# A change to a kernel

A Trainium2 kernel in raw Bass. Each change is traced through the code before it is run; then its result is given, and at the end why.

## The inputs

From the reference program:

~~~python
D_MODEL = 1024
BATCH = 1
SEQ = 512
DEPTH = 1
HEAD_DIM = 64
A_Q_HEADS = 8
A_KV_HEADS = 2
A_GROUP = A_Q_HEADS // A_KV_HEADS
B_GROUPS = ((128, 1), (512, 4), (2048, 16))
B_HEADS_PER_GROUP = 4
B_HEADS = B_HEADS_PER_GROUP * len(B_GROUPS)
GRID_W = 64
ROPE_THETA = 10000.0
Q_BLOCK = 128
N_EXPERTS = 16
EXPERT_FF = 1024
EC_CAPACITY_FACTOR = 2
NORM_EPS = 1e-6
NEG_INF = -1e30
A_Q_W = A_Q_HEADS * HEAD_DIM
A_KV_W = A_KV_HEADS * HEAD_DIM
B_W = B_HEADS * HEAD_DIM
B_OUT_W = B_HEADS_PER_GROUP * HEAD_DIM
N_IN = A_Q_W + 2 * A_KV_W + 3 * B_W + 2 * D_MODEL
kernel_name = "hybrid_gqa2drope_dilated_alibi_ecmoe"
_drawn_inputs = setup_inputs
def setup_inputs(seed: int = 0) -> dict:
    key = jax.random.key(seed)
    ks = jax.random.split(key, 16)
    f32 = jnp.float32
    nrm = lambda k, shape, fan_in: jax.random.normal(k, shape, f32) * (fan_in ** -0.5)
    gain = lambda k, shape: 1.0 + 0.02 * jax.random.normal(k, shape, f32)
    return {
        "x": jax.random.normal(ks[0], (BATCH, SEQ, D_MODEL), f32),
        "norm1_g": gain(ks[1], (DEPTH, D_MODEL)),
        "w_in": nrm(ks[2], (DEPTH, D_MODEL, N_IN), D_MODEL),
        "b_gates": 0.1 * jax.random.normal(ks[3], (DEPTH, 2 * D_MODEL), f32),
        "q_norm_g": gain(ks[4], (DEPTH, HEAD_DIM)),
        "k_norm_g": gain(ks[5], (DEPTH, HEAD_DIM)),
        "w_o_a": nrm(ks[6], (DEPTH, A_Q_W, D_MODEL), A_Q_W),
        "w_o_b": nrm(ks[7], (DEPTH, B_OUT_W, D_MODEL), B_OUT_W),
        "w_out": nrm(ks[8], (DEPTH, D_MODEL, D_MODEL), D_MODEL),
        "norm2_g": gain(ks[9], (DEPTH, D_MODEL)),
        "w_router": nrm(ks[10], (DEPTH, D_MODEL, N_EXPERTS), D_MODEL),
        "w_gate": nrm(ks[11], (DEPTH, N_EXPERTS, D_MODEL, EXPERT_FF), D_MODEL),
        "w_up": nrm(ks[12], (DEPTH, N_EXPERTS, D_MODEL, EXPERT_FF), D_MODEL),
        "w_down": nrm(ks[13], (DEPTH, N_EXPERTS, EXPERT_FF, D_MODEL), EXPERT_FF),
        "normf_g": gain(ks[14], (D_MODEL,)),
    }
def setup_inputs(seed=0):
    import zlib
    import numpy as np
    out = dict(_drawn_inputs(seed))
    spreads = {}
    factors = {'norm1_g': 7.175,
     'b_gates': 7.675,
     'q_norm_g': 8.0,
     'k_norm_g': 8.0,
     'norm2_g': 3.278,
     'normf_g': 2.876}
    for name, (base, spread) in spreads.items():
        noise = np.random.default_rng([zlib.crc32(name.encode()), seed]).standard_normal(out[name].shape)
        drawn = base * np.exp(spread * noise) if base else spread * noise
        out[name] = __import__('jax').numpy.asarray(drawn.astype(out[name].dtype))
    for name, factor in factors.items():
        out[name] = (out[name] * factor).astype(out[name].dtype)
    return out
~~~

## The kernel

This version passes the check below. Parts that the changes do not touch are left out, as marked.

~~~python
import math
from contextlib import ExitStack
import numpy as np
import concourse.bass as bass
from concourse import mybir
ALU = mybir.AluOpType
ACT = mybir.ActivationFunctionType
F32 = mybir.dt.float32
F32R = mybir.dt.float32r
AX = mybir.AxisListType.X
P = 128
SEQ = 512
D = 1024
NT = SEQ // P
KC = D // P
HD = 64
# ... lines 17 to 22 left out
NE = 16
FF = 1024
CAP = 2 * SEQ // NE
# ... lines 26 to 33 left out
COL_BK = COL_BQ + B_W
COL_BV = COL_BK + B_W
COL_GA = COL_BV + B_W
# ... lines 37 to 44 stand in the diff
def strips_in_order():
    out = [("a", i) for i in range((A_Q_W + 2 * A_KV_W) // P)]
    out += [("v", i) for i in (4, 5, 0, 1, 2, 3)]
# ... lines 48 to 51 left out
    return out + [("out", i) for i in range(D // P)]
def encoder_block(nc, x, norm1_g, w_in, b_gates, q_norm_g, k_norm_g, w_o_a, w_o_b, w_out, norm2_g,
# ... lines 54 to 60 left out
    x_t = x[0].rearrange("(i c) d -> i c d", c=NT)
# ... lines 62 to 64 left out
    def sb(name, shape, kib, dt=F32):
        return nc.alloc_sbuf_tensor_at(name, [P] + shape, dt, offset=base + int(kib * KIB))
# ... lines 67 to 107 left out
    x2 = sb("x2", [NT, D], 80)
    out_hi = sb("out_hi", [HALF_OUT, KC, P], W0, F32R)
    out_lo = sb("out_lo", [HALF_OUT, KC, P], W0 + 16, F32R)
    squares2 = sb("squares2", [D], 105.5)
    h2T = sb("h2T", [2, KC, P], 96)
# ... lines 113 to 119 stand in the diff
    w_rt = sb("w_rt", [KC, NE], 110.5)
    w_rt_wide = sb("w_rt_wide", [KC, 32], W0 + 28)
    four_parts = sb("four_parts", [2, P], W0 + 29)
    four_sum = sb("four_sum", [NE], W0 + 30)
    best = sb("best", [CAP], 101)
    left = sb("left", [2, SEQ // 2], 98)
    other = sb("other", [CAP], 100)
# ... lines 127 to 130 left out
    same_row = sb("same_row", [2, NE, NT], 103)
    above = sb("above", [2, NE, NT], 105.5)
    within = sb("within", [2, NE, NT], 106, F32R)
    rank = sb("rank", [2, NE, NT], 106.5)
    HALF = KC // 2
    PART = HALF // 2
    wide_slot = [sb(f"wslot{i}", [HALF * D], kib) for i, kib in
# ... lines 138 to 147 stand in the diff
    actT = sb("actT", [2, NT, P], 60)
    xinT = sb("xinT", [KC, 2 * CAP], 96)
    pick = sb("pick", [NT, 2, CAP], 100, F32R)
# ... lines 151 to 157 stand in the diff
    gf = sb("gf", [D], 100)
    ones_row = sb("ones_row", [P], 111)
    fin = sb("fin", [NT, D], W0)
# ... lines 161 to 164 left out
    ssq, rstd = small[:, 32:36], small[:, 36:40]
# ... lines 166 to 171 left out
    with ExitStack() as ctx:
        def sem(name):
            return ctx.enter_context(nc.semaphore(name))
        psum = ctx.enter_context(nc.psum_tensor("psum", [P, 8, 512], F32))
        bank = [psum[:, i, :] for i in range(8)]
# ... lines 177 to 185 left out
        g1_in = sem("g1_in")
        g1_spread = sem("g1_spread")
# ... lines 188 to 194 stand in the diff
        w_hi_done = sem("w_hi_done")
        neg_half_set = sem("neg_half_set")
# ... lines 197 to 203 left out
        proj_done = sem("proj_done")
# ... lines 205 to 227 left out
        silu_half = sem("silu_half")
        m_hi_done = sem("m_hi_done")
        m_lo_done = sem("m_lo_done")
        w_slot_in = [sem(f"w_slot_in{i}") for i in range(SLOTS + len(ONCE))]
        w_slot_used = [sem(f"w_slot_used{i}") for i in range(SLOTS + len(ONCE))]
# ... lines 233 to 237 left out
        sumsq2 = sem("sumsq2")
        ssq2_summed = sem("ssq2_summed")
        rstd2 = sem("rstd2")
        xn_hi_done = sem("xn_hi_done")
        xn_lo_done = sem("xn_lo_done")
        x2_turned = sem("x2_turned")
# ... lines 244 to 250 left out
        logits_done = sem("logits_done")
# ... lines 252 to 255 left out
        aff_hi_done = sem("aff_hi_done")
        aff_lo_done = sem("aff_lo_done")
        eight_taken = sem("eight_taken")
        least_done = sem("least_done")
# ... lines 260 to 266 stand in the diff
        gathered = sem("gathered")
        xin_read = sem("xin_read")
# ... lines 269 to 272 left out
        sig_done = sem("sig_done")
        act_done = sem("act_done")
        act_turned = sem("act_turned")
# ... lines 276 to 281 stand in the diff
        y_hi_done = sem("y_hi_done")
        y_lo_done = sem("y_lo_done")
        scattered = sem("scattered")
        added = sem("added")
# ... lines 286 to 292 left out
        groups = [("tok", kind, i, c) for kind, i in (("a", 0), ("a", 2), ("v", 4), ("v", 0)) for c in range(NT)]
# ... lines 294 to 302 left out
        NA = A_HEADS * NT
        RES0 = g_at[("res", 0, 0)]
        N_COL = 2 * NG * 2
        N_TOK = 4 * NT
# ... lines 307 to 328 left out
        def tile_summed(eng, c, p=None):
            if p is None:
                p = 2 if c == NT - 1 else 1
            eng.wait_ge(proj_read_dve, N_COL + g_at[("res", p, c)] - RES0 + 1)
        HALVES = [(w, h, e) for e in range(2) for h in range(2) for w in (w_gate, w_up)]
        HALVES += [(w_down, h, e) for e in range(2) for h in range(2)]
        PAIRS = NE // 2
# ... lines 336 to 349 left out
        def wait_part_used(eng, m):
            eng.wait_ge(w_slot_used[place_of(m)], turn_of(m) + 1)
# ... lines 352 to 378 left out
        OUT_PIECES = [(0, 0), (0, 1), (1, 0), (1, 1), (3, 1), (3, 0), (2, 0), (2, 1)]
        def sum_of(c, f):
# ... lines 381 to 387 stand in the diff
            return 2 * p + f + 2
        def wait_split(eng, n):
# ... lines 390 to 400 left out
        def wait_used(eng, n):
            kind, i = strips[n][0:2]
            if kind in "av":
                eng.wait_ge(proj_done, g_at[("tok", kind, (i >= 2) * 2 if kind == "a" else (i >= 4) * 4, NT - 1)] + 1)
            elif kind in "qk":
                eng.wait_ge(proj_done, g_at[("col",) + strips[n]] + 1)
            elif kind == "wo":
                eng.wait_ge(branch_done, 2 * (i + 1))
            else:
                eng.wait_ge(proj_done, g_at[("gate", i, int(kind == "gb"))] + 1)
        block = ctx.enter_context(nc.Block())
        @block.sync
        def _(sp):
            def load_x(c):
                sp.dma_start(x_in[:, c, :], x_t[:, c, :]).then_inc(x_tile_in[c], 16)
            def load_strip(n):
# ... lines 417 to 436 left out
                sp.dma_start(raw, w_in_k[:, :, col:col + P]).then_inc(done, 16)
# ... lines 438 to 441 left out
            def load_part(m):
                n = PART * D
                place = place_of(m)
                wait_place_free(sp, m)
                sp.dma_start(wslot[place][:, :, :].rearrange("p k n -> p (k n)"),
                             rows_of(m // 2)[:, n * (m % 2):n * (m % 2) + n]).then_inc(w_slot_in[place], 16)
            def load_half(half):
# ... lines 449 to 452 left out
                wait_place_free(sp, 2 * half)
                wait_place_free(sp, 2 * half + 1)
                place = place_of(2 * half)
                sp.dma_start(wide_slot[place // 2][:, :], rows_of(half)).then_inc(w_slot_in[place], 16)
            load_x(0)
            for n in range(len(strips)):
# ... lines 459 to 462 left out
                if strips[n] == ("wo", 2):
                    sp.wait_ge(pv_done, OA + OB)
                    load_part(0)
                    load_part(2)
# ... lines 467 to 473 stand in the diff
            load_half(2)
            sp.wait_ge(m_lo_done, KC)
            load_part(6)
            load_part(8)
# ... lines 478 to 487 stand in the diff
                if (c, f) in GAINED:
                    sp.wait_ge(fin_act_done, GAINED.index((c, f)) + 1)
                else:
                    sp.wait_ge(fin_done, FINISHED.index((c, f)) + 1)
                sp.dma_start(out_t[:, c, cols], fin[:, c, cols]).then_inc(out_written, 16)
            sp.wait_ge(out_written, 16 * 2 * NT)
        @block.gpsimd
        def _(pool):
            pool.memset(neg_half, -0.5).then_inc(neg_half_set, 1)
            pool.memset(aff_wide[:, :, NE:2 * NE], 0.0).then_inc(masks_set, 1)
            pool.wait_ge(neg_half_set, 1)
            def power(sums, into, n, width, counted, done, first):
                pool.tensor_scalar(into, sums, 1.0 / width, EPS, ALU.mult, ALU.add).then_inc(counted, 1)
                pool.wait_ge(counted, first + 1)
                pool.tensor_tensor(into, into, neg_half[:, 0:n], ALU.pow).then_inc(done, 1)
            def power_of_means(c, i):
                first, second = (ssq_half[:, 2 * c + f:2 * c + f + 1] for f in range(2))
                pool.wait_ge(ssq3, 2 * i + 2)
                pool.tensor_scalar(rstd[:, c:c + 1], second, first, EPS, ALU.add, ALU.add).then_inc(ssq3_summed, 1)
                pool.wait_ge(ssq3_summed, i + 1)
                pool.tensor_tensor(rstd[:, c:c + 1], rstd[:, c:c + 1], neg_half[:, 0:1], ALU.pow).then_inc(rstd3, 1)
# ... lines 509 to 517 left out
            for c in range(NT):
                pool.wait_ge(sumsq2, c + 1)
                if c == NT - 1:
                    pool.wait_ge(sumsq2, NT + 1)
                    pool.tensor_tensor(ssq[:, c:c + 1], ssq[:, c:c + 1], ssq_half[:, 0:1], ALU.add)\
                        .then_inc(ssq2_summed, 1)
                    pool.wait_ge(ssq2_summed, 1)
                power(ssq[:, c:c + 1], rstd[:, c:c + 1], 1, D, ms_done, rstd2, NT + c)
            pool.wait_ge(logits_done, NT)
            pool.memset(all_rows[:, :].bitcast(F32), 1.0).then_inc(masks_set, 1)
            pool.memset(later[:, 0:1].bitcast(F32), 0.0).then_inc(masks_set, 1)
# ... lines 529 to 537 stand in the diff
            for i, c in enumerate(SUM_TILES):
                power_of_means(c, i)
        @block.scalar
        def _(act_):
            act_.dma_start(ident[:, :], identity).then_inc(ident_in, 16)
            act_.dma_start(g1_row[0:1, :], norm1_g).then_inc(g1_in, 16)
            def square_x(c):
                act_.wait_ge(x_tile_in[c], 16)
# ... lines 546 to 549 left out
            def high_hT(c):
                act_.wait_ge(x_turned, c + 1)
                act_.activation(hT_hi[:, :, P * c:P * c + P], turned_two[c % 2], ACT.Copy).then_inc(hT_hi_done, 1)
            def split_hi(n):
# ... lines 554 to 561 left out
                act_.activation(hi, raw, ACT.Copy).then_inc(w_hi_done, 1)
# ... lines 563 to 585 left out
            def read_tok(kind, p, c):
                n = g_at[("tok", kind, p, c)]
                src = bank[bank_of[n]][:, 0:P * (2 if (kind, p) in (("a", 0), ("v", 4)) else 4)]
# ... lines 589 to 598 left out
            def read_turned(c):
                for b in range(3):
                    n = 3 * c + b
                    act_.wait_ge(a_turned, n + 1)
                    src = tp[n % 4][:, :].rearrange("p (h i) -> p h i", i=P)
# ... lines 604 to 623 left out
            def soft_exp(u, width, src):
                act_.wait_ge(nmax_done, u + 1)
                wait_probs_free(act_, u)
                act_.activation(probs_of(u)[:, 0:width], src, ACT.Exp, bias=column(nmax, u),
                                scale=1.0 if u < NA else -1.0,
# ... lines 629 to 644 left out
            def high_col(g, hh):
                _, kind, grp, hp = col_groups[g]
                act_.wait_ge(proj_done, N_TOK + g + 1)
                src = bank[bank_of[N_TOK + g]]
                half = slice(HD * hh, HD * hh + HD)
                other = slice(HD - HD * hh, 2 * HD - HD * hh)
                if kind == "q":
                    last = act_.activation(q_of(hp, hh, grp)[half, :], src[half, :], ACT.Copy,
                                           scale=SCALE / SLOPES[2 * hp + hh])
# ... lines 654 to 713 left out
            for j in range(KC):
# ... lines 715 to 729 left out
                act_.activation(mT_hi[:, j, :], m_a[:, :], ACT.Copy).then_inc(m_hi_done, 1)
            for n in range(len(strips) - RING, len(strips)):
                split_hi(n)
            def square_x2(n, c, p, cols, into):
                tile_summed(act_, c, p)
                if n:
                    act_.wait_ge(sumsq2, n)
                act_.activation(squares2[:, cols], x2[:, c, cols], ACT.Square, accum_out=into).then_inc(sumsq2, 1)
# ... lines 738 to 741 left out
            def square_rest(c):
                square_x2(c + 1, c, None, slice(D - 2 * P, D), ssq_half[:, 0:1])
            def read_h2(c):
                act_.wait_ge(x2_turned, c + 1)
                if c >= 2:
                    act_.wait_ge(logits_done, c - 1)
                act_.activation(h2T[:, c % 2, 0:HALF, :],
                                tp[2 * (c % 2)][:, :].rearrange("p (k i) -> p k i", i=P), ACT.Copy)\
                    .then_inc(h2T_act_done, 1)
            def route_exp(c):
                act_.wait_ge(smax_done, c + 1)
# ... lines 753 to 762 stand in the diff
                                ACT.Copy).then_inc(four_parts_read, 1)
            def read_two(c):
                read_four_parts()
            for step, c in ((square_tile, 0), (square_tile, 1), (read_h2, 0), (read_h2, 1), (high_xn, 0),
                            (read_two, 0), (high_xn, 1), (square_tile, 2), (route_exp, 0), (read_h2, 2), (route_exp, 1),
# ... lines 768 to 786 stand in the diff
                    act_.wait_ge(sum_lo_done, 1)
                act_.activation(sum_hi[SUM_TILES.index(c)][:, :], x2[:, c, :], ACT.Copy).then_inc(sum_hi_done, 1)
            def read_first_xin(n):
                act_.wait_ge(gathered, n + 1)
                act_.activation(xin_next[:, 2 * P * n:2 * P * n + 2 * P], bank[6 + n][:, 0:2 * P], ACT.Copy)\
                    .then_inc(xin_read, 1)
            def read_xin(p, f):
                act_.wait_ge(gathered, xin_count(p, f))
                act_.wait_ge(xin_turned, xin_count(p, f) - 2)
                act_.activation(xin_of[f][:, :], bank[6 + f][:, :], ACT.Copy).then_inc(xin_read, 1)
            def sigmoid(i):
# ... lines 798 to 804 stand in the diff
                                bank[2 * (i % 2)][:, :].rearrange("p (k i) -> p k i", i=P),
                                ACT.Copy).then_inc(actT_done, 1)
            def high_y(p, e):
                wait_part_used(act_, part_at(p, w_down, 1, e, HALF - 1))
                if p and e == 0:
                    act_.wait_ge(added, 8 * p)
                for f in range(2):
                    act_.activation(y_hi[CAP * e:CAP * e + CAP, SEQ * f:SEQ * f + SEQ],
                                    bank[4 + e][CAP * f:CAP * f + CAP, :], ACT.Copy).then_inc(y_hi_done, 1)
# ... lines 814 to 816 left out
            for p in range(PAIRS):
                if p == PAIRS - 1:
                    act_.wait_ge(give_turned, PAIRS)
                    act_.dma_start(gf[0:1, :], normf_g).then_inc(gf_in, 16)
                    act_.activation(ident_r[:, :], ident[:, :], ACT.Copy).then_inc(ident_r_done, 1)
# ... lines 822 to 824 left out
                    for f in range(2):
                        act_.activation(gf[:, SEQ * f:SEQ * f + SEQ], bank[2 + f][:, :], ACT.Copy).then_inc(gf_done, 1)
# ... lines 827 to 852 left out
        def _(pe):
# ... lines 854 to 876 left out
            def res_steps(p, c, k0, k1, parts_done=None):
# ... lines 878 to 884 left out
                for k in range(k0, k1):
                    if parts_done is not None:
                        pe.wait_ge(parts_done, k + 1)
                    mm = split_product(bank[bank_of[n]][:, 0:width * P], k, KC, [t[:, k, cols] for t in (mT_hi, mT_lo)],
# ... lines 889 to 891 left out
            def tok_group(kind, i, c):
# ... lines 893 to 896 left out
                for k in range(KC):
                    mm = split_product(bank[bank_of[n]][:, 0:P * width], k, KC, [t[:, k, cols] for t in (hT_hi, hT_lo)],
                                       [w[:, :, k, :] for w in parts])
                mm.then_inc(proj_done, 1)
            def col_steps(group, n0, k0, k1):
# ... lines 902 to 905 left out
                for k in range(k0, k1):
                    mm = split_product(bank[bank_of[n]], k, KC, [w[:, k, :] for w in parts_of(n0)[1:]],
# ... lines 908 to 915 left out
            def turn_a(c):
                pe.wait_ge(a_parts, c + 1)
                for b in range(3):
# ... lines 919 to 921 left out
                    for i in range(4):
                        src = q_parts[:, c % 2, 4 * b + i, :, :] if b < 2 else \
# ... lines 924 to 927 left out
            def first_group(c):
                s = at[("a", 0)]
                n, cols = g_at[("tok", "a", 0, c)], slice(P * c, P * c + P)
                into = bank[bank_of[n]][:, 0:2 * P]
# ... lines 932 to 946 left out
                for k in range(KC):
                    mm = pe.matmul(into, hT_lo[:, k, cols], first_hi[:, :, k, :], start=False, stop=(k == KC - 1))
# ... lines 949 to 953 left out
            for f in range(2):
                mm = pe.matmul(bank[2 + f][:, :], ones[0:1, :], g1_row[0:1, SEQ * f:SEQ * f + SEQ],
# ... lines 956 to 1009 left out
            def values_a(i):
# ... lines 1011 to 1014 left out
                for k in range(NT):
                    for hh in range(2):
                        mm = pe.matmul(tp[2][HD * hh:HD * hh + HD, :], vA[:, k, HD * kv:HD * kv + HD],
                                       pT[:, hh, k, :], start=(k == 0), stop=(k == NT - 1))
                mm.then_inc(pv_done, 1)
            def values_b(hp):
# ... lines 1021 to 1027 left out
                for g in range(1, NG):
                    for c in range(NT):
                        for hh in range(2):
                            v0 = HD * (g * B_HPG + 2 * hp + hh)
                            cols = slice(P * c, P * c + P)
                            mm = pe.matmul(tp[2][HD * hh:HD * hh + HD, cols], vB[:, c, v0:v0 + HD],
# ... lines 1034 to 1088 left out
            for j in range(KC):
# ... lines 1090 to 1098 left out
                for b, (k0, k1) in enumerate(((0, OA), (OA, OA + OB))):
                    for k in range(k0, k1):
                        mm = split_product(tp[2 * (j % 2) + b][:, :], k - k0, k1 - k0,
# ... lines 1102 to 1113 left out
            def route(c, k0=0, k1=KC):
# ... lines 1115 to 1118 left out
                for k in range(k0, k1):
                    mm = pe.matmul(bank[logit_bank[c]][:, 0:NE], h2T[:, c % 2, k, :], w_rt[:, k, :],
# ... lines 1121 to 1123 left out
            def route_two():
# ... lines 1125 to 1127 left out
                for k in range(KC):
                    j = k % 4
                    mm = pe.matmul(bank[logit_bank[1]][32 * j:32 * j + 32, P:3 * P], w_rt_wide[:, k, :],
# ... lines 1131 to 1176 left out
            pe.transpose(bank[2][:, 0:NE], least_row[0:NE, :], ident[0:NE, 0:NE]).then_inc(route_turned, 1)
# ... lines 1178 to 1181 left out
            pe.matmul(bank[1][:, 0:2 * NE], later[:, :], within[:, :, :, NT - 1], start=True, stop=False,
                      skip_group_check=True)
            pe.matmul(bank[1][:, NE:2 * NE], all_rows[:, :], within[:, 0, :, NT - 1], start=False, stop=True,
                      skip_group_check=True).then_inc(route_turned, 1)
            def gather_slots(p, into):
                pe.wait_ge(pick_done, NT + p)
                if p:
                    pe.wait_ge(act_done, 2 * p - 1)
# ... lines 1190 to 1196 stand in the diff
                cols = slice(2 * P * n, 2 * P * n + 2 * P)
                for part in (xn_hi, xn_lo):
                    mm = pe.matmul(bank[6 + n][:, 0:2 * P], pick[:, c, :, :], part[:, c, cols],
                                   start=(c == 0 and part is xn_hi), stop=(c == NT - 1 and part is xn_lo))
                if c == NT - 1:
                    mm.then_inc(gathered, 1)
# ... lines 1203 to 1208 left out
            def gather(p, f):
                if p >= 2:
                    pe.wait_ge(added, 8 * (p - 1))
                if p == 0:
                    pe.wait_ge(xin_read, 2)
                    pe.wait_ge(xn_lo_pool, 3)
                cols = slice(SEQ * f, SEQ * f + SEQ)
                for c in range(NT):
                    for part in (xn_hi, xn_lo):
                        mm = pe.matmul(bank[6 + f][:, :], pick[:, c, :, :], part[:, c, cols],
                                       start=(c == 0 and part is xn_hi), stop=(c == NT - 1 and part is xn_lo))
                mm.then_inc(gathered, 1)
# ... lines 1221 to 1231 left out
            def gate_up(p, e, between):
                for h in range(2):
# ... lines 1234 to 1246 left out
                    for step, (n, k) in enumerate(steps):
# ... lines 1248 to 1252 left out
                        for f in range(2):
                            mm = pe.matmul(bank[2 * e + n][CAP * f:CAP * f + CAP, :],
# ... lines 1255 to 1260 left out
            def turn_act(i):
                pe.wait_ge(act_done, i + 1)
                for k in range(NT):
                    part = act[:, i % 2, :].rearrange("p (i k) -> p k i", k=NT)[:, k, :]
                    t = pe.transpose(bank[2 * (i % 2)][:, P * k:P * k + P], part, ident[:, :])
                t.then_inc(act_turned, 1)
            def down(p, e, between):
                pe.wait_ge(actT_done, 2 * p + e + 1)
                if p:
                    pe.wait_ge(y_lo_done, 4 * (p - 1) + 2 * e + 2)
                    if p < PAIRS - 1 or e == 0:
                        pe.wait_ge(added, 8 * p)
                elif e == 0:
                    pe.wait_ge(give_done, 1)
                else:
                    pe.wait_ge(slot_aff_done, 4)
                for h in range(2):
                    for k in range(HALF):
# ... lines 1279 to 1281 left out
                        for f in range(2):
                            mm = pe.matmul(bank[4 + e][CAP * f:CAP * f + CAP, :],
# ... lines 1284 to 1286 left out
                        if k % PART == PART - 1:
                            mm.then_inc(w_slot_used[place_of(m)], 1)
                        between(HALF * h + k)
            def scatter(p, tiles):
                pe.wait_ge(give_done, p + 1)
                pe.wait_ge(y_lo_done, 4 * p + 4)
                for c in tiles:
                    for f in range(2):
                        if c >= 2:
                            pe.wait_ge(added, 8 * p + 2 * (c - 2) + f + 1)
                        elif c and p + 1 < PAIRS:
                            pe.wait_ge(xin_done, xin_count(p + 1, f))
                        for part in (y_hi, y_lo):
                            mm = pe.matmul(bank[added_bank(c, f)][:, :], give[:, p % 2, P * c:P * c + P],
                                           part[:, SEQ * f:SEQ * f + SEQ], start=(part is y_hi), stop=(part is y_lo))
# ... lines 1302 to 1308 stand in the diff
            for c in range(NT - 1):
                gather_first(c, 1)
# ... lines 1311 to 1330 left out
            def spread_gf():
                pe.wait_ge(gf_in, 16)
                pe.wait_ge(ones_row_set, 1)
                pe.wait_ge(give_done, PAIRS)
                for f in range(2):
                    mm = pe.matmul(bank[2 + f][:, :], ones_row[0:1, :], gf[0:1, SEQ * f:SEQ * f + SEQ],
                                   start=True, stop=True)
                mm.then_inc(gf_spread, 1)
# ... lines 1339 to 1425 left out
        def _(dve):
            steps = [0]
            def settle(ins):
                ins.then_inc(dve_step, 1)
                steps[0] += 1
                dve.wait_ge(dve_step, steps[0])
# ... lines 1432 to 1459 left out
            for n, g in enumerate((gq, gk)):
# ... lines 1461 to 1463 left out
                for b in range(2):
                    dst = rope_t[:, n, 1, :, :].rearrange("p c (a b i) -> p c a b i", a=2, b=2)[:, :, :, b, :]
                    src = rope_in[:, 1, :, :].rearrange("p c (a b i) -> p c a b i", a=2, b=2)[:, :, :, b, :]
# ... lines 1467 to 1521 left out
            def low_col(g, hh):
                _, kind, grp, hp = col_groups[g]
                dve.wait_ge(col_hi_done, 2 * g + hh + 1)
                src = bank[bank_of[N_TOK + g]]
                half = slice(HD * hh, HD * hh + HD)
# ... lines 1527 to 1590 left out
            for j in range(KC):
# ... lines 1592 to 1609 left out
                dve.tensor_tensor(m_a[:, :], m_a[:, :], m_b[:, :], ALU.add).then_inc(merged, 1)
# ... lines 1611 to 1613 left out
                dve.tensor_tensor(mT_lo[:, j, :], m_a[:, :], mT_hi[:, j, :].bitcast(F32), ALU.subtract)\
                    .then_inc(m_lo_done, 1)
            for n in range(len(strips) - RING, len(strips)):
                split_lo(n)
            def add_residual(p, c):
# ... lines 1619 to 1625 stand in the diff
            def read_h2(c, n=None, k0=HALF, k1=KC):
                dve.wait_ge(x2_turned, c + 1 if n is None else n)
                if c >= 2 and k0 == HALF:
                    dve.wait_ge(logits_done, c - 1)
                dve.tensor_copy(h2T[:, c % 2, k0:k1, :],
                                tp[2 * (c % 2) + 1][:, P * (k0 - HALF):P * (k1 - HALF)]
                                .rearrange("p (k i) -> p k i", i=P)).then_inc(h2T_dve_done, 1)
            def route_max(c):
                dve.wait_ge(logits_done, c + 1)
                settle(dve.tensor_reduce(smax[:, c:c + 1], bank[logit_bank[c]][:, 0:NE], AX, ALU.max, negate=True))
                dve.wait_ge(rstd2, c + 1)
                dve.tensor_scalar(logit[:, c, :], bank[logit_bank[c]][:, 0:NE], smax[:, c:c + 1], rstd[:, c:c + 1],
                                  ALU.add, ALU.mult).then_inc(smax_done, 1)
            def route_norm(c):
                dve.wait_ge(sexp_done, c + 1)
                settle(dve.reciprocal(sinv[:, c:c + 1], ssum[:, c:c + 1]))
                dve.tensor_scalar(aff[:, c, :], logit[:, c, :], sinv[:, c:c + 1], None, ALU.mult)\
                    .then_inc(aff_done, 1)
# ... lines 1644 to 1653 stand in the diff
                                     ALU.mult))
            for c in range(NT):
                add_residual(0, c)
            dve.memset(w_rt_wide[:, :, NE:32], 0.0).then_inc(w_rt_gap_set, 1)
            dve.tensor_reduce(four_sum[:, :], ident[:, :].rearrange("p (j e) -> p e j", j=4)[:, 0:NE, :], AX, ALU.add)\
                .then_inc(four_sum_set, 1)
            dve.tensor_copy(w_rt_wide[:, :, 0:NE], w_rt[:, :, :]).then_inc(w_rt_scaled, 1)
# ... lines 1661 to 1699 left out
            dve.tensor_copy(least_row[0:NE, :], least[0:NE, :].to_broadcast([NE, P])).then_inc(least_done, 1)
# ... lines 1701 to 1707 left out
            dve.tensor_tensor_scan(flat[2], flat[0], flat[1], 0.0, ALU.mult, ALU.add).then_inc(within_done, 1)
# ... lines 1709 to 1718 left out
            def make_pick(p, tiles=range(NT)):
                part = slice(tiles[0], tiles[-1] + 1)
                wide = [P, len(tiles), 2, CAP]
                place = slot_id[:, :].unsqueeze(1).unsqueeze(1).to_broadcast(wide)
                own = pos[:, part, 2 * p:2 * p + 2].unsqueeze(3).to_broadcast(wide)
                if p:
                    dve.wait_ge(give_turned, p)
# ... lines 1726 to 1732 stand in the diff
                    .then_inc(xin_done, 1)
            def read_turned_xin(p, f):
                dve.wait_ge(xin_turned, xin_count(p, f))
                gain = g2_rows[:, HALF * f:HALF * f + HALF].unsqueeze(2).to_broadcast([P, HALF, P])
                dve.tensor_tensor(xinT[:, HALF * f:HALF * f + HALF, :],
                                  bank[6 + f][:, :].rearrange("p (k i) -> p k i", i=P), gain, ALU.mult)\
                    .then_inc(xin_done, 1)
            def read_slots(p, src):
# ... lines 1741 to 1761 stand in the diff
                    dve.wait_ge(y_hi_done, 4 * p + 2 * e + f + 1)
                    rows, cols = slice(CAP * e, CAP * e + CAP), slice(SEQ * f, SEQ * f + SEQ)
                    dve.tensor_tensor(y_lo[rows, cols], bank[4 + e][CAP * f:CAP * f + CAP, :],
                                      y_hi[rows, cols].bitcast(F32), ALU.subtract).then_inc(y_lo_done, 1)
            def add(p, tiles=range(NT)):
# ... lines 1767 to 1781 stand in the diff
                if p:
                    add(p - 1, (0, 1))
                if p == PAIRS - 1:
                    add(p - 1, (2, 3))
                if 0 < p < PAIRS - 1:
# ... lines 1787 to 1808 left out
            def gain(c, f):
                cols = slice(SEQ * f, SEQ * f + SEQ)
                wait_sum(dve, c, f)
                dve.tensor_tensor(fin[:, c, cols], sum_of(c, f), gf[:, cols], ALU.mult).then_inc(gained, 1)
# ... lines 1813 to 1824 left out
def shape_constants():
    f = np.float32
    token = NT * np.arange(P)[:, None] + np.arange(NT)[None, :]
    half = HD // 2
# ... lines 1829 to 1863 left out
~~~

## The check

Each version is built for the chip and then run in the instruction-level simulator with its race detector on. The run must end, and the outputs must be finite and agree with the reference within bounds. A version can fail by a data race, a semaphore race, a deadlock, NaN or inf, wrong values, a read of memory that it has not written, or a refusal by the build. The simulator fills memory that was never written with NaN and refuses most reads of bytes that still belong to an earlier tile.

## Change 1, to the kernel above

~~~diff
--- before.py
+++ after.py
@@ -37,8 +37,8 @@
 COL_GB = COL_GA + D
 RING = 4
 SLOTS = 16
-FIRST_PARTED, LAST_PARTED = range(8, 14), range(92, 96)
-ONCE = (16, 7)
+FIRST_PARTED, LAST_PARTED = range(8, 15), range(92, 96)
+ONCE = (16, 7, 18, 19)
 HALF_OUT = D // P // 2
 SCALE = HD ** -0.5
 SLOPES = [2.0 ** (-8.0 * (i + 1) / B_HEADS) for i in range(B_HEADS)]
@@ -113,7 +113,7 @@
     LANES = 32 + NE
     aff_wide = sb("aff_wide", [NT, 32], 111)
     aff = aff_wide[:, :, 0:NE]
-    aff_parts = sb("aff_parts", [NT, NE, 2], 110.5, F32R)
+    aff_parts = sb("aff_parts", [NT, NE // 2, 3, 2], 110.25, F32R)
     pos = sb("pos", [NT, NE], 109.75)
     slot_id = sb("slot_id", [CAP], 110)
     logit = sb("logit", [NT, NE], 110.25)
@@ -138,10 +138,9 @@
                  enumerate((W0 + 32, 0, 16, W0 + 48, 32, 64, W0 + 64, W0 + 80))]
     wslot = [wide[:, PART * D * i:PART * D * (i + 1)].rearrange("p (k n) -> p k n", n=D)
              for wide in wide_slot for i in range(2)]
-    wslot += [sb(f"wslot_once{i}", [PART, D], 48 + 8 * i) for i in range(2)]
+    wslot += [sb(f"wslot_once{i}", [PART, D], kib) for i, kib in enumerate((48, 56, 80, 88))]
     xn_hi = sb("xn_hi", [NT, D], W0, F32R)
     xn_lo = sb("xn_lo", [NT, D], W0 + 16, F32R)
-    xn_raw = [sb(f"xn_raw{i}", [SEQ], kib) for i, kib in enumerate((107.5, 96))]
     y_hi = sb("y_hi", [D], 48, F32R)
     y_lo = sb("y_lo", [D], 52, F32R)
     give = sb("give", [2, SEQ], 56, F32R)
@@ -151,7 +150,8 @@
     act = sb("act", [2, SEQ], 105.5)
     xin_next = sb("xin_next", [SEQ], 102)
     xin_of = (xin_next, act[:, 0, :])
-    slot_aff = sb("slot_aff", [2, 2], 109.5)
+    slot_vals = sb("slot_vals", [2, 2, 3], 109.5)
+    slot_fac = sb("slot_fac", [2, 2], 109.5625)
     sum_hi = [sb(f"sum_hi{i}", [D], kib, F32R) for i, kib in enumerate((W0, W0 + 4, W0 + 8, 80))]
     sum_lo = [sb(f"sum_lo{i}", [D], kib, F32R) for i, kib in enumerate((W0 + 16, W0 + 20, W0 + 24, 84))]
     ident_r = sb("ident_r", [P], W0 + 28, F32R)
@@ -188,7 +188,6 @@
         rope_parts_in = sem("rope_parts_in")
         gains_in = sem("gains_in")
         x_tile_in = [sem(f"x_tile_in{c}") for c in range(NT)]
-        x_again_in = [sem(f"x_again_in{c}") for c in range(NT)]
         dist_in = sem("dist_in")
         w_raw_in = [sem(f"w_raw_in{i}") for i in range(RING + 2)]
         w_split = sem("w_split")
@@ -260,7 +259,6 @@
         masks_set = sem("masks_set")
         later_done = sem("later_done")
         within_done = sem("within_done")
-        xn_copied = sem("xn_copied")
         xn_lo_pool = sem("xn_lo_pool")
         pos_done = sem("pos_done")
         pick_done = sem("pick_done")
@@ -276,6 +274,7 @@
         actT_done = sem("actT_done")
         slots_gathered = sem("slots_gathered")
         slot_aff_done = sem("slot_aff_done")
+        slot_fac_done = sem("slot_fac_done")
         ident_r_done = sem("ident_r_done")
         sum_hi_done = sem("sum_hi_done")
         sum_lo_done = sem("sum_lo_done")
@@ -381,7 +380,7 @@
             return bank[SUM_BANKS[c] + f]
         def wait_sum(eng, c, f):
             eng.wait_ge(scattered, 8 * (PAIRS - 1) + LAST_PIECES.index((c, f)) + 1)
-        LOW_BY_POOL = [(3, 0), (2, 1), (3, 1)]
+        LOW_BY_POOL = [(2, 1), (3, 0), (3, 1)]
         def added_bank(c, f):
             return 4 + 2 * (c % 2) + f
         def xin_count(p, f):
@@ -467,7 +466,7 @@
                 if strips[n] == ("out", D // P - 1):
                     sp.wait_ge(branch_done, 2 * KC)
                     for c in range(NT):
-                        sp.dma_start(x2[:, c, :], x_t[:, c, :]).then_inc(x_again_in[c], 16)
+                        sp.dma_start(x2[:, c, :], x_t[:, c, :]).then_inc(x_tile_in[c], 16)
                     sp.wait_ge(proj_done, g_at[("gate", KC - 1, 1)] + 1)
                     load_part(1)
                     load_part(3)
@@ -478,10 +477,19 @@
             wait_split(sp, len(strips) - 1)
             load_part(9)
             load_part(10)
+            sp.wait_ge(sumsq2, 2)
+            sp.wait_ge(x2_turned, 2)
+            sp.wait_ge(xn_lo_done, 4)
+            load_part(18)
             sp.wait_ge(proj_done, len(groups))
             for m in (7, 11, 12, 13, 14, 15, 16, 17):
                 load_part(m)
-            for half in range(9, len(HALVES) * PAIRS):
+            sp.wait_ge(sumsq2, NT + 1)
+            sp.wait_ge(x2_turned, NT + 1)
+            sp.wait_ge(xn_lo_done, 5)
+            sp.wait_ge(xn_lo_pool, len(LOW_BY_POOL))
+            load_part(19)
+            for half in range(10, len(HALVES) * PAIRS):
                 load_half(half)
             for n, (c, f) in enumerate(OUT_PIECES):
                 cols = slice(SEQ * f, SEQ * f + SEQ)
@@ -529,9 +537,11 @@
             pool.memset(same_row[:, :, :, 0], 0.0).then_inc(masks_set, 1)
             pool.memset(same_row[:, :, :, 1:NT], 1.0).then_inc(masks_set, 1)
             for n, (c, h) in enumerate(LOW_BY_POOL):
-                pool.wait_ge(xn_copied, n + 1)
+                pool.wait_ge(xn_hi_done, c + 1)
                 cols = slice(SEQ * h, SEQ * h + SEQ)
-                pool.tensor_tensor(xn_lo[:, c, cols], xn_raw[n % 2][:, :], xn_hi[:, c, cols].bitcast(F32),
+                pool.tensor_tensor(xn_lo[:, c, cols].rearrange("p (k i) -> p k i", k=HALF),
+                                   x2[:, c, cols].rearrange("p (i k) -> p k i", k=HALF),
+                                   xn_hi[:, c, cols].rearrange("p (k i) -> p k i", k=HALF).bitcast(F32),
                                    ALU.subtract).then_inc(xn_lo_pool, 1)
             pool.wait_ge(aff_lo_done, 1)
             pool.memset(ones_row[0:1, :], 1.0).then_inc(ones_row_set, 1)
@@ -753,10 +763,10 @@
                 act_.activation(logit[:, c, :], logit[:, c, :], ACT.Exp,
                                 accum_out=ssum[:, c:c + 1]).then_inc(sexp_done, 1)
             def high_xn(c):
-                act_.wait_ge(rstd2, c + 1)
+                tile_summed(act_, c)
                 act_.activation(xn_hi[:, c, :].rearrange("p (h k i) -> p h k i", h=2, k=HALF),
-                                x2[:, c, :].rearrange("p (h i k) -> p h k i", h=2, k=HALF), ACT.Copy,
-                                scale=rstd[:, c:c + 1]).then_inc(xn_hi_done, 1)
+                                x2[:, c, :].rearrange("p (h i k) -> p h k i", h=2, k=HALF), ACT.Copy)\
+                    .then_inc(xn_hi_done, 1)
             def read_four_parts():
                 act_.wait_ge(four_parts_done, 1)
                 act_.activation(four_parts[:, :, :].rearrange("p c i -> p (c i)"), bank[logit_bank[1]][:, P:3 * P],
@@ -768,19 +778,11 @@
                             (high_xn, 2), (read_h2, 3), (square_most, 3), (route_exp, 2), (square_rest, 3),
                             (route_exp, 3), (high_xn, 3)):
                 step(c)
-            act_.wait_ge(proj_done, len(groups))
-            for n, (c, h) in enumerate(LOW_BY_POOL):
-                cols = slice(SEQ * h, SEQ * h + SEQ)
-                if n == 0:
-                    act_.wait_ge(sumsq2, NT + 1)
-                    act_.wait_ge(logits_done, NT)
-                if n >= 2:
-                    act_.wait_ge(xn_lo_pool, n - 1)
-                act_.activation(xn_raw[n % 2][:, :].rearrange("p (k i) -> p k i", k=HALF),
-                                x2[:, c, cols].rearrange("p (i k) -> p k i", k=HALF), ACT.Copy,
-                                scale=rstd[:, c:c + 1]).then_inc(xn_copied, 1)
             act_.wait_ge(aff_done, NT)
-            act_.activation(aff_parts[:, :, :, 0], aff[:, :, :], ACT.Copy).then_inc(aff_hi_done, 1)
+            act_.activation(aff_parts[:, :, :, 0:2, 0], aff[:, :, :].rearrange("p c (q e) -> p c q e", e=2), ACT.Copy)
+            act_.wait_ge(rstd2, NT)
+            act_.activation(aff_parts[:, :, :, 2, 0], rstd[:, :].unsqueeze(2).to_broadcast([P, NT, PAIRS]), ACT.Copy)\
+                .then_inc(aff_hi_done, 1)
             def high_sum(c):
                 act_.wait_ge(added, 8 * (PAIRS - 2) + 2 * c + 2)
                 if c == 2:
@@ -798,7 +800,9 @@
                 wait_part_used(act_, part_at(i // 2, w_gate, 1, i % 2, HALF - 1))
                 if i >= 2:
                     act_.wait_ge(act_turned, i - 1)
-                act_.activation(act[:, i % 2, :], bank[2 * (i % 2)][:, :], ACT.Sigmoid).then_inc(sig_done, 1)
+                act_.wait_ge(slot_aff_done, 4 * (i // 2 + 1))
+                act_.activation(act[:, i % 2, :], bank[2 * (i % 2)][:, :], ACT.Sigmoid,
+                                scale=slot_vals[:, i // 2 % 2, i % 2, 2:3]).then_inc(sig_done, 1)
             def read_act(i):
                 act_.wait_ge(act_turned, i + 1)
                 act_.activation(actT[:, i % 2, :, :],
@@ -1190,7 +1194,7 @@
                 else:
                     pe.wait_ge(aff_lo_done, 1)
                 for c in range(NT):
-                    mm = pe.matmul(into[:, 0:4], pick[:, c, :, :], aff_parts[:, c, 2 * p:2 * p + 2, :],
+                    mm = pe.matmul(into[:, 0:6], pick[:, c, :, :], aff_parts[:, c, p, :, :],
                                    start=(c == 0), stop=(c == NT - 1))
                 mm.then_inc(slots_gathered, 1)
             def gather_first(c, n):
@@ -1302,7 +1306,7 @@
                         mm.then_inc(scattered, 1)
             keep_clock(3)
             pe.wait_ge(xn_lo_done, 5)
-            pe.wait_ge(xn_lo_pool, 1)
+            pe.wait_ge(xn_lo_pool, 2)
             for c in range(NT):
                 pe.wait_ge(pick_done, c + 1)
                 gather_first(c, 0)
@@ -1619,7 +1623,7 @@
                 n = g_at[("res", p, c)]
                 dve.wait_ge(proj_done, n + 1)
                 if p == 0:
-                    dve.wait_ge(x_again_in[c], 16)
+                    dve.wait_ge(x_tile_in[c], 2 * 16)
                 first, width = res_part(p, c)
                 part = x2[:, c, P * first:P * (first + width)]
                 dve.tensor_tensor(part, part, bank[bank_of[n]][:, 0:P * width], ALU.add).then_inc(proj_read_dve, 1)
@@ -1644,10 +1648,10 @@
             def low_xn(c, h):
                 dve.wait_ge(xn_hi_done, c + 1)
                 cols = slice(SEQ * h, SEQ * h + SEQ)
-                dve.scalar_tensor_tensor(xn_lo[:, c, cols].rearrange("p (k i) -> p k i", k=HALF),
-                                         x2[:, c, cols].rearrange("p (i k) -> p k i", k=HALF), rstd[:, c:c + 1],
-                                         xn_hi[:, c, cols].rearrange("p (k i) -> p k i", k=HALF).bitcast(F32),
-                                         ALU.mult, ALU.subtract).then_inc(xn_lo_done, 1)
+                dve.tensor_tensor(xn_lo[:, c, cols].rearrange("p (k i) -> p k i", k=HALF),
+                                  x2[:, c, cols].rearrange("p (i k) -> p k i", k=HALF),
+                                  xn_hi[:, c, cols].rearrange("p (k i) -> p k i", k=HALF).bitcast(F32),
+                                  ALU.subtract).then_inc(xn_lo_done, 1)
             dve.wait_ge(router_in, 16 * 2)
             dve.wait_ge(gains_in, 16 * 3)
             settle(dve.tensor_tensor(w_rt[:, :, :], w_rt[:, :, :], g2.unsqueeze(2).to_broadcast([P, KC, NE]),
@@ -1726,7 +1730,6 @@
                 dve.tensor_tensor(pick[:, part, :, :], place, own, ALU.is_equal).then_inc(pick_done, 1)
             def read_first_turned(n):
                 dve.wait_ge(xin_turned, n + 1)
-                dve.wait_ge(xn_lo_pool, 2)
                 gain = g2_rows[:, 2 * n:2 * n + 2].unsqueeze(2).to_broadcast([P, 2, P])
                 dve.tensor_tensor(xinT[:, 2 * n:2 * n + 2, :],
                                   bank[4 + n][:, 0:2 * P].rearrange("p (k i) -> p k i", i=P), gain, ALU.mult)\
@@ -1741,21 +1744,26 @@
                 dve.wait_ge(slots_gathered, p + 1)
                 for e in range(2):
                     for f in range(2):
-                        dve.tensor_reduce(slot_aff[CAP * f:CAP * f + CAP, p % 2, e:e + 1],
-                                          src[CAP * e:CAP * e + CAP, 2 * e:2 * e + 2], AX, ALU.add)\
-                            .then_inc(slot_aff_done, 1)
+                        dve.tensor_reduce(slot_vals[CAP * f:CAP * f + CAP, p % 2, e, :],
+                                          src[CAP * e:CAP * e + CAP, 0:6].rearrange("p (v s) -> p v s", s=2),
+                                          AX, ALU.add).then_inc(slot_aff_done, 1)
+                dve.wait_ge(slot_aff_done, 4 * (p + 1))
+                vals = slot_vals[:, p % 2, :, :].rearrange("p e v -> p (e v)")
+                dve.tensor_tensor(slot_fac[:, p % 2, :], vals[:, 0:5:4], vals[:, 2:6:3], ALU.mult)\
+                    .then_inc(slot_fac_done, 1)
             def read_give(p, src):
                 dve.wait_ge(give_turned, p + 1)
                 dve.tensor_copy(give[:, p % 2, :], src[:, :]).then_inc(give_done, 1)
             def activate(i):
                 a = act[:, i % 2, :]
                 dve.wait_ge(sig_done, i + 1)
-                dve.tensor_tensor(a, a, bank[2 * (i % 2)][:, :], ALU.mult).then_inc(silu_half, 1)
+                dve.scalar_tensor_tensor(a, bank[2 * (i % 2)][:, :], slot_vals[:, i // 2 % 2, i % 2, 2:3], a,
+                                         ALU.mult, ALU.mult).then_inc(silu_half, 1)
                 dve.wait_ge(silu_half, i + 1)
                 wait_part_used(dve, part_at(i // 2, w_up, 1, i % 2, HALF - 1))
                 if i % 2 == 0:
-                    dve.wait_ge(slot_aff_done, 4 * (i // 2 + 1))
-                dve.scalar_tensor_tensor(a, a, slot_aff[:, i // 2 % 2, i % 2:i % 2 + 1], bank[2 * (i % 2) + 1][:, :],
+                    dve.wait_ge(slot_fac_done, i // 2 + 1)
+                dve.scalar_tensor_tensor(a, a, slot_fac[:, i // 2 % 2, i % 2:i % 2 + 1], bank[2 * (i % 2) + 1][:, :],
                                          ALU.mult, ALU.mult).then_inc(act_done, 1)
             def low_y(p, e):
                 for f in range(2):
@@ -1767,15 +1775,30 @@
                 for n in range(2 * tiles[0], 2 * tiles[-1] + 2):
                     c, f = divmod(n, 2)
                     dve.wait_ge(scattered, 8 * p + n + 1)
-                    part = x2[:, c, SEQ * f:SEQ * f + SEQ]
-                    dve.tensor_tensor(part, part, bank[added_bank(c, f)][:, :], ALU.add).then_inc(added, 1)
+                    cols = slice(SEQ * f, SEQ * f + SEQ)
+                    part = x2[:, c, cols]
+                    if p:
+                        dve.tensor_tensor(part, part, bank[added_bank(c, f)][:, :], ALU.add).then_inc(added, 1)
+                        continue
+                    if n == 0:
+                        wait_part_used(dve, 18)
+                        wait_part_used(dve, 19)
+                    high, low = (t[:, c, cols].rearrange("p (k i) -> p i k", k=HALF).bitcast(F32)
+                                 for t in (xn_hi, xn_lo))
+                    by_row = part.rearrange("p (i k) -> p i k", k=HALF)
+                    dve.tensor_tensor(by_row, bank[added_bank(c, f)][:, :].rearrange("p (i k) -> p i k", k=HALF), high,
+                                      ALU.add).then_inc(added, 1)
+                    dve.wait_ge(added, n + 1)
+                    settle(dve.tensor_tensor(by_row, by_row, low, ALU.add))
             for c in range(NT):
                 make_pick(0, [c])
             read_first_turned(0)
             read_first_turned(1)
             dve.wait_ge(aff_hi_done, 1)
-            dve.tensor_tensor(aff_parts[:, :, :, 1], aff[:, :, :], aff_parts[:, :, :, 0].bitcast(F32),
-                              ALU.subtract).then_inc(aff_lo_done, 1)
+            dve.tensor_tensor(aff_parts[:, :, :, 0:2, 1], aff[:, :, :].rearrange("p c (q e) -> p c q e", e=2),
+                              aff_parts[:, :, :, 0:2, 0].bitcast(F32), ALU.subtract)
+            dve.tensor_tensor(aff_parts[:, :, :, 2, 1], rstd[:, :].unsqueeze(2).to_broadcast([P, NT, PAIRS]),
+                              aff_parts[:, :, :, 2, 0].bitcast(F32), ALU.subtract).then_inc(aff_lo_done, 1)
             read_turned_xin(0, 1)
             read_slots(0, bank[5])
             for p in range(PAIRS):
~~~

### Trace

1. Hunks in order.
   - Constants: `FIRST_PARTED` becomes 8..14, and `ONCE` gains parts 18 and 19.
   - `aff_parts` becomes `[4, 8, 3, 2]` at 110.25 KiB.
   - `wslot_once` gets places at 80 and 88; `xn_raw` is removed.
   - `slot_aff` becomes `slot_vals` and `slot_fac`.
   - `x_again_in` is folded into `x_tile_in`; `xn_copied` is removed; `slot_fac_done` is new.
   - `LOW_BY_POOL` is reordered.
   - SP loads 18 and 19 early, and halves start at 10.
   - Pool computes low parts straight from `x2`.
   - `high_xn` drops its scale. ACT fills `aff_parts`, and sigmoid gets a pointer scale.
   - PE gathers six columns and waits for `xn_lo_pool` 2.
   - DVE changes `low_xn`, `read_slots`, `activate` and `add`.

2. Places.
   - A once-slot holds `PART * D * 4` = 2*1024*4 = 8192 bytes. Place 18 covers 80..88 KiB and place 19 covers 88..96. `x2` is 16 KiB at 80, so they lie on tiles 0,1 and tiles 2,3.
   - Is every half loaded once? Parts 18 and 19 are half 9, and `range(10, ...)` starts at half 10.
   - If places run over the parts outside `ONCE`, four names leave by part 19, so half 10 starts at 20-4 = 16, place 0. The old list gave half 9 as 18-2 = 16, place 0. The aligned wide slots shift by one half, matching `FIRST_PARTED`'s end. The bodies of `place_of` and `turn_of` are left out.

3. Is x2 tile 0 or 1 still read when part 18 lands?
   - Once it is summed, its readers are the squares, the PE turns, `high_xn` and `low_xn`.
   - SP waits for `sumsq2` 2 (`square_tile` 0 and 1), `x2_turned` 2 and `xn_lo_done` 4. The reordered Pool list holds the same three pairs, so DVE keeps (0,0),(0,1),(1,0),(1,1),(2,0). Their call order is left out; in natural order four increments close tiles 0 and 1. Each low waited for `xn_hi_done`, which covers `high_xn`.

4. Part 19 overwrites tiles 2 and 3.
   - Waits are `sumsq2` 5, `x2_turned` 5, `xn_lo_done` 5 and `xn_lo_pool` 3.
   - The step list makes squares 0, 1, 2, `square_most` and `square_rest`: five. `x2_turned` 5 needs two turns of tile 3, as `read_h2`'s `n` argument suggests; the turn lines are left out. The lows count 5+3.
   - Could these waits hang? They depend on routing work, which needs no expert weight, so no cycle appears.

5. x2 is rebuilt in `add` for p = 0.
   - At n=0 DVE waits `scattered` 1, then both parts used, then writes `by_row` = bank + high, waits `added` 1, and adds low. At n=3: c=1, f=1, `added` 4. At n=7: `scattered` 8, `added` 8.
   - Layout: `xn_hi[c,h,k,i] = x2[c,h,4i+k]`. The view `(k i) -> i k` of a half gives `[128,4]` with element (i,k), equal to `by_row` and the bank view. The values agree element by element.
   - Are `xn_hi` and `xn_lo` intact? Gathers of later pairs read them anyway, and `high_sum` over W0 waits for `added` above 48.
   - `added` rises before low is added. Does someone read x2 on it? The visible waiters at these counts free PSUM or `y`; `high_sum` waits far later. `settle` closes the second write.
   - Only one PSUM tensor input is used, as the Trainium skill's PSUM page requires.

6. Pool's lows lose the `xn_copied` wait, which carried `logits_done` and `proj_done`.
   - `xn_lo` tile 3 starts at W0+28, over `w_rt_wide`, `four_parts` and `four_sum`, which feed routing. Pool already executes `pool.wait_ge(logits_done, NT)` above the loop, so those PE reads have finished.
   - The `out_lo` weights underneath are read before tile 3's logits, since those need its last residual part.
   - x2 itself is complete: `xn_hi_done` c+1 follows `tile_summed`.

7. `high_xn` drops `rstd2`.
   - Did that wait protect `out_hi` at W0? `rstd2` c+1 needs only `sumsq2`, which ACT itself raised earlier after the same `tile_summed`. ACT's preceding `read_h2` waits remain. No PE ordering is lost. The direct `tile_summed` covers the x2 read.

8. `aff_parts`.
   - 4*8*3*2*4 = 768 bytes, 110.25 to 111, covers `logit` (256 bytes) and `w_rt` (512 bytes). ACT writes after `aff_done` NT; each `route_norm` reads `logit` before that, and all logits used `w_rt` or its copy `w_rt_wide` earlier. Closed.
   - The first of two ACT writes carries no increment, and likewise on DVE. The two outputs are disjoint, and the Trainium skill's PSUM page states that ScalarE and VectorE queues are strict FIFO with updates on completion, so the second's increment follows the first.
   - Pool's `ones_row` memset over `aff` waits for `aff_lo_done`, raised on the second op.
   - `rstd` is guarded by `rstd2` NT. Its later rewrite waits for `ssq3`, in the final norm.
   - Shape `[P,4,8,2]` has three free dimensions, and `pick` already uses three.

9. Slots.
   - The matmul moves six columns: v = aff0, aff1, rstd, each as high and low. Reduction over s gives three values for expert e.
   - Flattened, `0:5:4` gives columns 0 and 4 (aff0 of e=0, aff1 of e=1) and `2:6:3` gives 2 and 5 (rstd). Correct.
   - `slot_vals` is 48 bytes at 109.5 and `slot_fac` 16 bytes at 109.5625; `act` ends at 109.5 and `pos` starts at 109.75. Other tenants of that gap are not printed.
   - DVE waits for `slot_aff_done` 4(p+1) before the product, closing the same-engine read-after-write.

10. Sigmoid.
    - For i=0 it waits for 4, for i=7 16, for i=15 32. `read_slots(p)` had to precede `activate(2p)` on DVE before as well, since that call waited for DVE's own increments, so no new cycle appears.
    - Overwrite of slot p%2 by p+2 comes after DVE's `sig_done` for pair p.
    - Values: (r*g')*sigmoid(r*g')*(aff*r)*u' equals the normalised form. The scale and `scalar_tensor_tensor` operands are legal: one PSUM tensor, one SBUF tensor, one SBUF scalar.

11. First gathers.
    - `gather_first` n=0 and 1 read columns 0..511, half 0. They need (3,0), now second in the Pool list, and PE waits for 2. `gather(0,1)` waits for 3. Correct.
    - `read_first_turned` dropped its Pool wait, which guarded `xn_raw[1]` at 96, now gone.

12. `x_tile_in` reuse.
    - The second DMA is issued after `branch_done` 2*KC, far downstream of everything needing the first 16. DVE waits for 32, reachable only with both complete, and the first uses cannot be met by the second's increments.
    - Precision: high plus low keeps about full fp32, the same pair the experts already consume.

13. No fault is established. The riskiest access is the weight DMA over x2 tiles 2 and 3, closed by the waits on `sumsq2`, `x2_turned`, `xn_lo_done` and `xn_lo_pool`; the DVE rebuild is closed by `wait_part_used(dve, 18)` and `19`. Residual doubt lies in the unprinted place arithmetic, turn counts and small-buffer addresses. The forecast is a pass.

Verdict before the run: it passes the check (chance of passing: 80 in 100).

### Result

The version passed the check. It also gave the right result on a Trainium2 chip.

## Why change 1 passed

A near version read memory that it had not written, or went out of bounds:

~~~text
RuntimeError: Attempt to read data for sbuf tensor aff_parts_99 (id: 56) accessed memory that's potentially conflicting with
  - logit_102 (line 66, 
~~~

From that version to this one:

~~~diff
--- before.py
+++ after.py
@@ -1796,6 +1796,8 @@
             read_first_turned(1)
             dve.wait_ge(aff_hi_done, 1)
-            dve.tensor_tensor(aff_parts[:, :, :, 1], aff[:, :, :], aff_parts[:, :, :, 0].bitcast(F32),
-                              ALU.subtract).then_inc(aff_lo_done, 1)
+            dve.tensor_tensor(aff_parts[:, :, :, 0:2, 1], aff[:, :, :].rearrange("p c (q e) -> p c q e", e=2),
+                              aff_parts[:, :, :, 0:2, 0].bitcast(F32), ALU.subtract)
+            dve.tensor_tensor(aff_parts[:, :, :, 2, 1], rstd[:, :].unsqueeze(2).to_broadcast([P, NT, PAIRS]),
+                              aff_parts[:, :, :, 2, 0].bitcast(F32), ALU.subtract).then_inc(aff_lo_done, 1)
             read_turned_xin(0, 1)
             read_slots(0, bank[5])
~~~

The tightest point is the relaid `aff_parts`. It holds three values per expert pair, each with a high and a low column, over bytes that `logit` and `w_rt` used before. The code requires all six columns written as `aff_parts` before `into[:, 0:6]` is gathered. ACT writes the high columns, `[:, :, :, 0:2, 0]` and `[:, :, :, 2, 0]`. DVE writes the low ones, `[:, :, :, 0:2, 1]` and `[:, :, :, 2, 1]`, and reads only high columns of `aff_parts`. The increment on the second DVE instruction raises `aff_lo_done`, on which PE waits.

The near version keeps the old DVE line. On the new shape, `aff_parts[:, :, :, 1]` means value 1 with both columns, and `aff_parts[:, :, :, 0]` means value 0 with both columns. The low column of value 0 has no writer. At the start of the tensor its bytes still belong to `logit`, as both tensors start at 110.25 KiB. The message names a read of `aff_parts` in conflict with `logit`. The reader is likely that DVE subtraction, since it comes before the PE gather. The message shown does not name the instruction. The rule, from the message and the checker, is that most reads under the new name of bytes last written as another tensor are refused.

The trace in hindsight. The forecast was right. Step 8 mattered most: it set `aff_parts` over `logit` (768 bytes from 110.25 to 111) and ordered the overwrite. Step 9 lists the six columns. Neither sets out a writer for each column, which is the check that the near version fails, so the main risk is closed only in part. Step 2 rests on unprinted `place_of` and `turn_of`. Steps 3 and 4 rest on unprinted call and turn order. "no new cycle appears" in step 10 rests on partly unprinted ACT and DVE loops, and the gap at 109.5 in step 9 on unprinted buffers. The passing run settles these doubts for this version in the simulator, and the chip run gave the right result.

To carry over. When a buffer laid over older tensors gains an axis, re-read every partial index on it and list a writer for each column before the first read. An index such as `[:, :, :, 0]` still builds here but selects different columns.
